# A change to a kernel

A Trainium2 kernel in raw Bass. Each change is traced through the code before it is run; then its result is given, and at the end why.

## The inputs

From the reference program:

~~~python
D_MODEL = 1024
BATCH = 1
SEQ = 256
DEPTH = 2
GRID_W = 64
CTX_LEN = 256
EPS = 1e-6
ROPE_BASE = 10000.0
F32 = jnp.float32
ML_HEADS = 4
ML_QK = 128
ML_V = 256
ML_CHUNK = 64
ML_QKW = ML_HEADS * ML_QK
ML_W = ML_HEADS * ML_V
SSD_HEADS = 16
SSD_P = 64
SSD_N = 64
SSD_GROUPS = 2
SSD_HPG = SSD_HEADS // SSD_GROUPS
SSD_CONV = 5
SSD_CHUNK = 64
SSD_W = SSD_HEADS * SSD_P
SSD_GN = SSD_GROUPS * SSD_N
SSD_XBC = SSD_W + 2 * SSD_GN
MLA_HEADS = 8
MLA_NOPE = 64
MLA_ROPE = 32
MLA_V = 64
MLA_Q_RANK = 384
MLA_KV_RANK = 256
MLA_SCALE = (MLA_NOPE + MLA_ROPE) ** -0.5
Q_BLOCK = 128
RW_HEADS = 16
RW_N = 64
RW_DECAY_RANK = 64
RW_A_RANK = 64
RW_GATE_RANK = 128
RW_W = RW_HEADS * RW_N
N_EXPERTS = 16
N_GROUPS = 4
EXPERTS_PER_GROUP = N_EXPERTS // N_GROUPS
TOP_K = 2
EXPERT_FF = 512
AB_SPLITS = (ML_QKW, ML_QKW, ML_W, ML_W, 2 * ML_HEADS, 2 * ML_HEADS, SSD_W, SSD_XBC, 2 * SSD_HEADS)
AB_IN = sum(AB_SPLITS)
AB_OUT = ML_W + SSD_W
MLA_IN = sum(MLA_SPLITS)
RW_IN = sum(RW_SPLITS)
~~~

The reference program's inputs, by name, type and shape:

~~~text
x: float32 [1, 256, 1024]
c: float32 [1, 1024]
ctx: float32 [1, 256, 1024]
c_ctx: float32 [1024]
w_mod: float32 [2, 1024, 6144]
b_mod: float32 [2, 6144]
norm_g: float32 [2, 4, 1024]
ab_w_in: float32 [1, 1024, 5424]
ab_w_out: float32 [1, 2048, 1024]
ml_i_bias: float32 [1, 2, 4]
ml_f_bias: float32 [1, 2, 4]
ml_norm: float32 [1, 1024]
ssd_conv_w: float32 [1, 5, 1280]
ssd_conv_b: float32 [1, 1280]
ssd_dt_bias: float32 [1, 2, 16]
ssd_a_log: float32 [1, 2, 16]
ssd_d: float32 [1, 16]
ssd_norm: float32 [1, 1024]
cd_w_in: float32 [1, 1024, 4128]
cd_w_out: float32 [1, 1536, 1024]
mla_qn: float32 [1, 384]
mla_w_uq: float32 [1, 384, 768]
mla_kvn: float32 [1, 256]
mla_w_ukv: float32 [1, 256, 1024]
rw_mu: float32 [1, 3456]
rw_w0: float32 [1, 2, 1024]
rw_w2: float32 [1, 2, 64, 1024]
rw_a0: float32 [1, 2, 1024]
rw_a2: float32 [1, 2, 64, 1024]
rw_g2: float32 [1, 128, 1024]
rw_kk: float32 [1, 1024]
rw_ka: float32 [1, 1024]
rw_rk: float32 [1, 16, 64]
rw_ln: float32 [1, 1024]
router_w: float32 [1024, 16]
router_bias: float32 [16]
exp_w_gate: float32 [2, 16, 1024, 512]
exp_w_up: float32 [2, 16, 1024, 512]
exp_w_down: float32 [2, 16, 512, 1024]
sh_w_gate: float32 [2, 1024, 512]
sh_w_up: float32 [2, 1024, 512]
sh_w_down: float32 [2, 512, 1024]
~~~

## The kernel

This version passes the check below. Parts that the changes do not touch are left out, as marked.

~~~python
from contextlib import ExitStack
import numpy as np
import concourse.bass as bass
from concourse import mybir
F32 = mybir.dt.float32
F32R = mybir.dt.float32r
ALU = mybir.AluOpType
ACT = mybir.ActivationFunctionType
AX = mybir.AxisListType
P = 128
D = 1024
KD = D // P
NC_, NL = 256, 256
T = NC_ + NL
TT = T // P
# ... lines 16 to 24 left out
L = 64
# ... lines 26 to 30 left out
BLOCK = 32
# ... lines 32 to 43 left out
NVT = -(-NVEC // P)
# ... lines 45 to 48 left out
def constants():
# ... lines 50 to 69 left out
    one = np.ones((P, 2, 8, L), np.float32)
# ... lines 71 to 73 left out
    rows = NL // 64
# ... lines 75 to 90 left out
    def tick(self, *labels):
        self.n += 1
        for label in map(self.steps.name, labels):
            self.steps.new[label] = [self.name, self.n]
        return 1
    def step(self, ins, *labels):
        ins.then_inc(self.sem, self.tick(*labels))
        self.e.wait_ge(self.sem, self.n)
        return ins
    def wait_ge(self, sem, value):
        if sem is not None and self.waited.get(id(sem), 0) < value:
            self.waited[id(sem)] = value
            self.e.wait_ge(sem, value)
def program(nc, A, out, known):
    steps = Steps(known)
    with ExitStack() as ctx:
        def sb(name, shape):
            return ctx.enter_context(nc.sbuf_tensor(name, shape, F32))
        def semaphore(name):
            return ctx.enter_context(nc.semaphore(name))
        pe_done, act_done = semaphore("tensor_steps_done"), semaphore("scalar_steps_done")
        dve_done, pool_done = semaphore("vector_steps_done"), semaphore("gpsimd_steps_done")
# ... lines 113 to 115 left out
        def at(label):
            name, value = steps.known.get(steps.name(label), (None, 0))
            return done.get(name), value
# ... lines 119 to 123 left out
        y_stored, y_gathered = [semaphore(f"y_stored_{i}") for i in range(2)], [semaphore(f"y_gathered_{i}") for i in range(TT)]
# ... lines 125 to 130 left out
        ident, ones, blockones = sb("ident", [P, P]), sb("ones", [P, P]), sb("blockones", [P, P])
# ... lines 132 to 145 left out
        y_sorted = nc.dram_tensor("y_sorted", (n_slots - BLOCK, D), F32, kind="Internal").ap()
# ... lines 147 to 157 left out
        banks = ctx.enter_context(nc.psum_tensor("banks", [P, 8, 512], F32))
        ps = [banks[:, i, :] for i in range(8)]
        def region(at, *shape, rows=P):
            n = int(np.prod(shape))
            assert at + n <= 35000
            return shaped(arena[0:rows, at:at + n], shape)
# ... lines 164 to 271 left out
        def mms(o, pairs, first=True, last=True):
# ... lines 273 to 277 left out
        def vmul(o, a, b):
            return nc.vector.tensor_tensor(o, a, b, ALU.mult)
        def vadd(o, a, b):
            return nc.vector.tensor_tensor(o, a, b, ALU.add)
# ... lines 282 to 290 left out
        class Norm:
# ... lines 292 to 305 left out
            def sum_quarters(self, k, quarters=range(4), first=None, last=None):
                first, last = k == 0 if first is None else first, k == self.n - 1 if last is None else last
# ... lines 308 to 341 left out
        def load_all():
            xin = region(0, TT, D)
            rows = region(4096, NVT, P)
# ... lines 345 to 447 left out
        def modulation():
            rows = region(30000, 4, 512)
# ... lines 450 to 589 left out
        def parts_of(j):
            key, _ = split_jobs[j]
            high, low = rooms_of_parts[key[0] == "z"][j % 2]
# ... lines 593 to 604 left out
        def split_low(j, *also):
            high, low = parts_of(j)
# ... lines 607 to 615 left out
        def project_gates():
            def pe_():
# ... lines 618 to 622 left out
                for j in range(N_GATE_JOBS):
                    o = bank("pg", 1 + j)
                    high, low = parts_of(j)
# ... lines 626 to 717 left out
        def project_rest():
# ... lines 719 to 723 left out
            columns = ps[7]
# ... lines 725 to 746 left out
            def convolution():
                for f in range(10):
                    o = halves_of(slots[:, f % 2, :])
                    if f >= 2:
                        dve.wait_ge(*at(("conv silu", f - 2)))
# ... lines 752 to 757 left out
            def dve_():
# ... lines 759 to 761 left out
                dve.wait_ge(*at("columns"))
                nc.vector.tensor_copy(a_cols[:, 64:128], columns[:, 0:64]).then_inc(dve_done, dve.tick())
                nc.vector.tensor_scalar(a_cols[:, 128:384], columns[:, 64:320], -1.0, None, ALU.mult).then_inc(dve_done, dve.tick())
                nc.vector.tensor_copy(a_cols[:, 384:576], columns[:, 320:512]).then_inc(dve_done, dve.tick())
                dve.wait_ge(*at(("turned", 0, 11)))
# ... lines 767 to 769 left out
            def turn_rows():
                pe.wait_ge(*at("g rows"))
                pe.wait_ge(*at("B rows"))
                pe.wait_ge(*at("em rows"))
# ... lines 774 to 782 left out
                m.then_inc(pe_done, pe.tick("columns"))
            jobs = [(key, f) for key in ("q", "k", ("v", 0), ("v", 1), ("o", 0), ("o", 1), ("z", 0), ("z", 1)) for f in range(4)]
            def pe_():
                for j, (key, f) in enumerate(jobs):
                    J = N_GATE_JOBS + j
                    high, low = parts_of(J)
                    pe.wait_ge(*at(("w low", J)))
# ... lines 790 to 819 left out
            def act_():
# ... lines 821 to 837 left out
                for j, (key, f) in enumerate(jobs):
                    if j == 4:
                        for e in range(2):
                            act.wait_ge(*at(("m", e)))
                            nc.scalar.activation(a_em[:, e], a_em[:, e], ACT.Exp, scale=-1.0).then_inc(act_done, act.tick("em rows"))
                        soft_act(tmp32, "dt")
                    if j == 22:
                        act.wait_ge(*at(("conv silu", 9)))
# ... lines 846 to 852 left out
                    if f == 1:
                        if j > 3:
                            act.wait_ge(*at(("turned", 0, 3 + j // 4)))
                        copy_row(0, 4 + j // 4, ps[5], scratch[:])
                    if 12 <= j < 22:
                        t = j - 12
                        act.wait_ge(*at(("conv", t, CONV - 1)))
                        nc.scalar.activation(xs(t, 0, T), halves_of(slots[:, t % 2, :]), ACT.Silu).then_inc(act_done, act.tick(("conv silu", t)))
# ... lines 861 to 864 left out
        def exponent_tiles(it, d, n_rows, row, rows_d, off_bank, diag_bank):
# ... lines 866 to 868 left out
            nc.tensor.matmul(diag_bank, ident[:], a_mask[:, d], start=False, stop=True).then_inc(pe_done, pe.tick(("expo", it)))
# ... lines 870 to 882 left out
        def mlstm():
# ... lines 884 to 897 left out
            def pe_():
# ... lines 899 to 906 left out
                def exponents(it):
# ... lines 908 to 912 left out
                    nc.tensor.matmul(ps[3], ident[0:8, row:row + 1].to_broadcast([8, P]), a_negm[:, d], start=True, stop=True).then_inc(
# ... lines 914 to 930 left out
            def act_():
# ... lines 932 to 939 left out
                for it in range(n):
                    hd, d = head(it)
                    for i, t in enumerate(tile_order[d]):
# ... lines 943 to 945 left out
                        if d == 0:
                            act.wait_ge(*at(("inv", at_)))
                            nc.scalar.activation(token_tile(it, t), tile_bank(it, i)[:, 0:MLV], ACT.Copy, scale=head_inv[:, at_:at_ + 1]).then_inc(
# ... lines 949 to 955 left out
            def dve_():
                def mask(it):
# ... lines 958 to 960 left out
                    vadd(ps[4], ps[3], a_mask[:, it % 2]).then_inc(dve_done, dve.tick(("masked", it)))
                def weights_row(it, i):
# ... lines 963 to 966 left out
                    for c0, c1 in spans:
                        e = a_e[:, it % 2, s, c0:c1]
                        vmul(e, e, qk_cols(s, c0, c1)).then_inc(dve_done, dve.tick(("sD", it, s)))
                def finish_tile(it, i):
# ... lines 971 to 977 left out
                    if d == 1:
                        o = token_tile(it, t)
                        dve.wait_ge(*at(("tile out", 4 * (it - 1) + t)))
                        nc.vector.scalar_tensor_tensor(o, tile_bank(it, i)[:, 0:MLV], inv, o, ALU.mult, ALU.add).then_inc(
# ... lines 982 to 999 left out
        def mlstm_out():
# ... lines 1001 to 1004 left out
            def pe_():
                beside.pe_first(3)
                for k in range(8):
# ... lines 1008 to 1014 left out
                    m.then_inc(pe_done, pe.tick(("h turned", k)))
                beside.pe_rest(3)
            def act_():
                nc.scalar.activation(head_sums, head_sums, ACT.Sqrt, bias=epsc[:], scale=1.0 / MLV).then_inc(act_done, act.tick("head roots"))
                act.wait_ge(*at("head inverses"))
                for j in range(1, 16, 2):
                    x, inv = head_tile(j)
                    nc.scalar.activation(x, x, ACT.Copy, scale=inv).then_inc(act_done, act.tick(("normed", j)))
                beside.act_()
            def dve_():
# ... lines 1025 to 1029 left out
                for k in range(8):
                    dve.wait_ge(*at(("h turned", k)))
# ... lines 1032 to 1071 left out
        def ssd():
# ... lines 1073 to 1112 left out
            def dve_():
                def mask(it):
# ... lines 1115 to 1118 left out
                    vadd(masked[:, it % 2], ps[it % 4], a_mask[:, it % 2]).then_inc(dve_done, dve.tick(("masked", it)))
# ... lines 1120 to 1134 left out
            def read_pair(p):
# ... lines 1136 to 1140 left out
                vmul(z, z, x).then_inc(dve_done, dve.tick())
            block(pe_, act_, dve_)
        mix_high, mix_low = parts_region(0, 16, T), parts_region(8192, 16, T)
        def ssd_norm():
# ... lines 1145 to 1152 left out
            def split_mix_high(k):
                nc.scalar.activation(mix_high[:, k, :], a_oz[:, k, :], ACT.Copy).then_inc(act_done, act.tick(("mix high", k)))
# ... lines 1155 to 1165 left out
            def split_mix_low(k):
                dve.wait_ge(*at(("mix high", k)))
# ... lines 1168 to 1182 left out
        def out_projection(l, mix, kt, c0, y, w_at, norm_y):
# ... lines 1184 to 1189 left out
            def pe_():
                for t in range(16):
                    j, q = divmod(t, 4)
                    pe.wait_ge(*at(("w low", t)))
                    for f in range(2):
                        c = slice(f * P, (f + 1) * P)
                        pairs = []
                        for k in range(kq):
                            pe.wait_ge(*at(("mix low", q * kq + k)))
# ... lines 1199 to 1210 left out
            def act_():
                def split_high(t):
# ... lines 1213 to 1215 left out
                    nc.scalar.activation(w_high[:, t % 2], landed(t), ACT.Copy).then_inc(act_done, act.tick(("w high", t)))
                split_high(0)
                split_high(1)
                for k in range(8, kt):
                    nc.scalar.activation(mix_high[:, k, :], mix[:, k, :], ACT.Copy).then_inc(act_done, act.tick(("mix high", k)))
# ... lines 1221 to 1229 left out
            def pool_():
                for t in range(16):
                    pool.wait_ge(*at(("w high", t)))
                    nc.gpsimd.tensor_tensor(w_low[:, t % 2], landed(t), whole(w_high[:, t % 2]), ALU.subtract).then_inc(pool_done, pool.tick(("w low", t), *((let_go(("out", l, t // 4)),) if t % 4 == 3 else ())))
            def dve_():
                for k in range(8, kt):
                    dve.wait_ge(*at(("mix high", k)))
                    vsub(mix_low[:, k, :], mix[:, k, :], whole(mix_high[:, k, :])).then_inc(dve_done, dve.tick(("mix low", k)))
# ... lines 1238 to 1241 left out
        def out_projection_whole(l, mix, kt, c0, y, norm_y):
            n = T - c0
            def pe_():
                for j in range(8):
                    w = weights(("out", l, j // 2))
                    c = slice(P * (j % 2), P * (j % 2) + P)
# ... lines 1248 to 1253 left out
            def act_():
                for j in range(0, 8, 2):
                    act.wait_ge(*at(("op", j)))
                    nc.scalar.activation(y[:, j, c0:T], ps[j][:, 0:n], ACT.Copy).then_inc(act_done, act.tick(("op", "read", j)))
                    act.wait_ge(*at(("op", "read", j)))
                    norm_y.square(act, j, y[:, j, c0:T])
            def dve_():
                for j in range(1, 8, 2):
                    dve.wait_ge(*at(("op", j)))
                    dve.step(nc.vector.tensor_copy(y[:, j, c0:T], ps[j][:, 0:n]), ("op", "read", j))
                    norm_y.square(dve, j, y[:, j, c0:T])
# ... lines 1265 to 1272 stand in the diff
        m_rw, m_bias, m_logit_parts = region(16800, KD, 32), region(8544, NE), region(17056, T)
# ... lines 1274 to 1280 stand in the diff
        m_yg = region(10424, TT, 2, D)
        rooms = region(22712, 3 * SLOT), region(10424, 3 * SLOT)
        half_landed = [[semaphore(f"gate_up_half_{h}_landed_{i}") for i in range(3)] for h in range(2)]
        down_landed = [semaphore(f"down_landed_{i}") for i in range(3)]
        loads_before = [0, 0, 0]
        moe_blocks_before, x_pairs_before = [0], [0]
        def moe_block(l, c0, next_norm=None):
            n, nt, nb = T - c0, (T - c0) // P, n_blocks(l)
            in_place = [len(range(p, nb, 3)) for p in range(3)]
            first_of = [sum(in_place[:p]) for p in range(3)]
            ng = (nb + 1) // 2
            y0, x0, w0 = moe_blocks_before[0], x_pairs_before[0], list(loads_before)
            moe_blocks_before[0] += nb
# ... lines 1294 to 1301 left out
            def rows_of(i):
                return slice(block_of(i) * BLOCK, block_of(i) * BLOCK + BLOCK)
# ... lines 1304 to 1308 left out
            over = m_t[:, 512:512 + NE * (n // BLOCK - 1)].rearrange("p (e j) -> p e j", e=NE)
# ... lines 1310 to 1312 left out
            sums, roots = m_t[:, 1600:1600 + nt], m_t[:, 1604:1604 + nt]
            aff, sel, rank, mask, weight, gates, slot1, late = range(8)
            lower, number, block_no = m_rc[:, 0:16].rearrange("p (i j) -> p i j", i=4), m_rc[:, 16:32], m_rc[:, 32:80]
            limits, quarters = m_rc[:, 80:80 + n // BLOCK - 1], m_rc[:, 96:112]
# ... lines 1317 to 1319 left out
            def sp_():
# ... lines 1321 to 1324 left out
                def load_half(i, h, expert, **how):
                    p, k = i % 3, slice(4 * h, 4 * h + 4)
                    nc.sync.dma_start(expert_weights(p, 0)[:, k, :], of_expert("exp_w_gate", i, expert)[:, k, :], **how).then_inc(half_landed[h][p], 16)
                    nc.sync.dma_start(expert_weights(p, 1)[:, k, :], of_expert("exp_w_up", i, expert)[:, k, :], **how).then_inc(half_landed[h][p], 16)
# ... lines 1329 to 1344 left out
                for i in range(3, nb):
# ... lines 1346 to 1348 left out
                    sp.wait_ge(*at(("first half", i - 3)))
                    load_half(i, 0, expert, cond=new)
                    sp.wait_ge(*at(("gate up", i - 3)))
                    load_half(i, 1, expert, cond=new)
                    if i > 3:
                        sp.wait_ge(*at(("down", i - 4)))
                        load_down(i - 1, before, cond=before_new)
                    before, before_new = expert, new
                sp.wait_ge(*at(("down", nb - 4)))
                load_down(nb - 1, before, cond=before_new)
                if issued[0] < len(pieces):
                    sp.wait_ge(*at(("down", max(range(2, nb, 3)))))
# ... lines 1361 to 1368 left out
            def pe_():
# ... lines 1370 to 1373 left out
                for j in range(2 * nt):
# ... lines 1375 to 1379 left out
                    t, half = divmod(j, 2)
                    if j >= 5:
                        pe.wait_ge(*at(("tokens out", j - 5)))
                    for i in range(4):
                        m = nc.tensor.transpose(ps[1 + j % 5][:, i * P:(i + 1) * P],
                                                m_v[:, 4 * half + i, c0 + t * P:c0 + (t + 1) * P], ident[:])
# ... lines 1386 to 1400 left out
                for f in range(4):
                    if f == 3:
                        pe.wait_ge(*at(("shared silu", 0)))
                    shared_rows(1, f, ps[3 + f], "u")
                w = weights(("sh", l, 2))
                for d in range(2 * nt):
                    t, half = divmod(d, 2)
                    if d == 0:
                        for k in range(4):
                            pe.wait_ge(*at(("shared hidden", k)))
                    if d >= 5:
                        pe.wait_ge(*at(("shared out", d - 5)))
                    if d == 2 * nt - 1:
                        turn_x(0)
                    last = d == 2 * nt - 1
                    mms(ps[2 + d % 5], [(m_silu[:, k, t * P:(t + 1) * P], w[:, k, 512 * half:512 * half + 512]) for k in range(4)]).then_inc(
                        pe_done, pe.tick(("shared d", d), *(("shared down", let_go(("sh", l, 2))) if last else ())))
                for i in range(nb + 1):
# ... lines 1419 to 1425 stand in the diff
                        turn_x(i // 2 + 1)
                    if i > 0:
                        down(i - 1)
                    if l == 1 and i in turns_at:
                        turn_h(turns_at.index(i))
                    if l == 1 and i == nb - 2:
                        gain_rows()
                for t in range(nt if l == 0 else 0):
                    pe.wait_ge(*at(("y scaled", t)))
                    for k in range(KD):
                        at_ = 256 * (k % 2) + P * (t % 2)
                        m = nc.tensor.transpose(ps[4 * (t // 2) + k // 2][:, at_:at_ + P], m_ysh[:, t, k * P:(k + 1) * P], ident[:])
                    m.then_inc(pe_done, pe.tick(("y turned", t)))
                if next_norm:
                    for i in range(2 * KD):
                        s, k = divmod(i, KD)
# ... lines 1442 to 1445 left out
            def turn_h(j):
                t, half = divmod(j, 2)
                if j >= 2:
                    pe.wait_ge(*at(("h row", j - 2)))
                for i in range(4):
                    m = nc.tensor.transpose(ps[5 + half][:, i * P:(i + 1) * P], h[:, 4 * half + i, c0 + t * P:c0 + (t + 1) * P], ident[:])
                m.then_inc(pe_done, pe.tick(("h turned", j)))
            def gain_rows():
                for half in range(2):
                    pe.wait_ge(*at(("h row", 2 + half)))
                    for i in range(4):
                        k = 4 * half + i
                        m = nc.tensor.matmul(ps[5 + half][:, i * P:(i + 1) * P], moda[:, 3, k, 1:2].to_broadcast([P, P]), ident[:],
# ... lines 1459 to 1463 left out
                    o = ps[7][:, t * NE:(t + 1) * NE]
                    mms(o, [(m_before, flat16[mask][:, t, :])] + [(ones[:], flat16[mask][:, s, :]) for s in range(t)])
                mms(ps[7][:, 64:64 + NE], [(ones[:], flat16[mask][:, s, :]) for s in range(nt)]).then_inc(pe_done, pe.tick("positions"))
            def turn_x(g):
                pe.wait_ge(x_landed[(x0 + g) % 2], 32 * ((x0 + g) // 2 + 1))
                pe.wait_ge(*at("positions used"))
                pe.wait_ge(*at(("x out", g - 1)))
                for k in range(KD):
                    m = nc.tensor.transpose(ps[7][:, k * 64:(k + 1) * 64], m_x[0:64, g % 2, k * P:(k + 1) * P], ident[0:64, 0:64])
                m.then_inc(pe_done, pe.tick(("x turned", g)))
            def gate_up(i, part):
                p, g, o = i % 3, i // 2, ps[i % 2]
# ... lines 1476 to 1509 stand in the diff
                nc.scalar.activation(m_logit_parts[:, 0:n], ps[0][:, 0:n], ACT.Copy).then_inc(act_done, act.tick("parts out"))
                act.wait_ge(*at("logits"))
                nc.scalar.activation(t16[aff], ps[7][:, 0:NE * nt].rearrange("p (t g e) -> p t g e", t=nt, g=4), ACT.Sigmoid).then_inc(act_done, act.tick("affinities"))
                for j in range(2 * nt):
                    act.wait_ge(*at(("tokens", j)))
                    nc.scalar.activation(m_vtok[:, j // 2, 512 * (j % 2):512 * (j % 2) + 512], ps[1 + j % 5], ACT.Copy).then_inc(act_done, act.tick(("tokens out", j)))
                for f in range(4):
                    act.wait_ge(*at(("g", f)))
                    nc.scalar.activation(m_silu[:, f, 0:n], ps[(6, 0, 1, 2)[f]][:, 0:n], ACT.Silu).then_inc(act_done, act.tick(("shared silu", f)))
                def load_x(g):
                    for j in range(2):
                        nc.scalar.dma_start(m_x[BLOCK * j:BLOCK * j + BLOCK, g % 2, :], x_sorted[rows_of(min(2 * g + j, nb - 1)), :]).then_inc(
# ... lines 1522 to 1528 stand in the diff
                    act.wait_ge(*at(("gate up", 2 * g - 3)))
                    nc.scalar.activation(m_xt[:, g % 2].rearrange("p k t -> p (k t)"), ps[7], ACT.Copy).then_inc(act_done, act.tick(("x out", g)))
                act.wait_ge(rows_scattered, 32 * (TT + nt if l else TT))
                act.wait_ge(*at(("u", 3)))
                load_x(0)
                load_x(1)
                act.wait_ge(*at("tables used"))
                x_out(0)
                load_x(2)
# ... lines 1538 to 1552 stand in the diff
                        nc.scalar.activation(m_htok[:, j // 2, 512 * (j % 2):512 * (j % 2) + 512], ps[5 + j % 2], ACT.Copy).then_inc(
                            act_done, act.tick(("h row", j)))
                if l == 1:
                    for half in range(2):
                        act.wait_ge(*at(("gain row", half)))
                        nc.scalar.activation(m_gain[:, 512 * half:512 * half + 512], ps[5 + half], ACT.Copy).then_inc(
                            act_done, act.tick(("gain", half)))
                for t in range(nt):
                    act.wait_ge(*at(("y", t)))
                    nc.scalar.activation(m_squares[l][:, t, :], m_ysh[:, t, :], ACT.Square, accum_out=sums[:, t:t + 1]).then_inc(act_done, act.tick(("y squared", t)))
                    act.wait_ge(*at(("y squared", t)))
                    nc.scalar.activation(roots[:, t:t + 1], sums[:, t:t + 1], ACT.Sqrt, bias=epsc[:], scale=1.0 / D).then_inc(act_done, act.tick(("y root", t)))
                if next_norm:
                    for i in range(2 * KD):
                        s, k = divmod(i, KD)
                        act.wait_ge(*at(("h", s, k)))
                        next_norm.square(act, i, h[:, k, 256 * s:256 * s + 256])
            def rank_of(x, out, a, tag):
# ... lines 1571 to 1576 left out
                dve.step(vmul(e_, e_, lower.unsqueeze(1).to_broadcast([P, a, 4, 4])))
                dve.step(vadd(g_, g_, e_))
                dve.step(v.tensor_reduce(out, g_, AX.X, ALU.add))
            def route_masks():
                v = nc.vector
                dve.wait_ge(*at("affinities"))
                dve.step(vadd(flat16[sel], flat16[aff], m_bias.unsqueeze(1).to_broadcast([P, nt, NE])))
# ... lines 1584 to 1587 left out
                dve.step(vmul(flat16[late], flat16[mask], flat16[sel]))
                dve.step(v.tensor_reduce(pair_sum, t16[late], AX.X, ALU.add))
                rank_of(pair_sum, group_rank, nt, "group")
                dve.step(v.tensor_scalar(group_rank, group_rank, 1.0, None, ALU.is_lt))
                dve.step(vmul(t16[mask], t16[mask], group_rank.unsqueeze(3).to_broadcast([P, nt, 4, 4])), "mask")
# ... lines 1593 to 1596 left out
            def route_slots():
# ... lines 1598 to 1602 left out
                J = n // BLOCK - 1
                dve.step(v.tensor_tensor(over, count.unsqueeze(2).to_broadcast([P, NE, J]),
                                         limits.unsqueeze(1).to_broadcast([P, NE, J]), ALU.is_gt))
                dve.step(v.tensor_reduce(more, over, AX.X, ALU.add))
                dve.step(v.tensor_tensor_scan(upto, ones[:, 0:NE], more, 0.0, ALU.mult, ALU.add))
                dve.step(vadd(upto, upto, number))
                dve.step(vsub(start, upto, more))
                dve.step(v.tensor_scalar(start, start, float(BLOCK), 1.0, ALU.mult, ALU.add))
                dve.step(v.tensor_tensor(flat16[late], pos, start.unsqueeze(1).to_broadcast([P, nt, NE]), ALU.add), "positions used")
                dve.step(vmul(flat16[slot1], flat16[late], flat16[mask]))
                a, s, b = slot_rows[:, :, 0:1], tiny[:, 9, :, 0:1], slot_rows[:, :, 1:2]
                dve.step(v.tensor_reduce(a, flat16[slot1], AX.X, ALU.max))
                dve.step(v.tensor_reduce(s, flat16[slot1], AX.X, ALU.add))
                dve.step(vsub(b, s, a))
                dve.step(v.tensor_scalar(slots[:, 0:nt, :], slot_rows, -1.0, None, ALU.add), "slots")
                used, expert, new = block_row[:, 0, :], block_row[:, 0, :], block_row[:, 1, :]
                dve.step(v.tensor_scalar(end, upto, 1.0, None, ALU.add))
# ... lines 1620 to 1622 left out
                dve.step(v.tensor_reduce(expert, by_block, AX.X, ALU.add))
# ... lines 1624 to 1627 left out
                for i, x in ((0, a), (1, b)):
                    dve.step(v.tensor_tensor(flat16[late], flat16[slot1], x.to_broadcast([P, nt, NE]), ALU.is_equal))
                    dve.step(vmul(flat16[late], flat16[late], flat16[gates]))
                    dve.step(v.tensor_reduce(slot_gates[:, 0:nt, i:i + 1], flat16[late], AX.X, ALU.add), "tables used")
            def dve_():
                one = nc.vector.scalar_tensor_tensor
                route_masks()
                route_slots()
                for f in range(4):
                    dve.wait_ge(*at(("shared silu", f)))
                    dve.wait_ge(*at(("u", f)))
                    t_ = m_silu[:, f, 0:n]
                    vmul(t_, ps[3 + f][:, 0:n], t_).then_inc(dve_done, dve.tick(("shared hidden", f)))
                dve.wait_ge(rows_scattered, 32 * (TT + nt if l else TT))
# ... lines 1642 to 1662 stand in the diff
                        scale_of(1, a)
                for t in range(nt):
                    y = m_ysh[:, t, :]
                    dve.wait_ge(y_gathered[t], 32 * (l + 1) if t < 2 else 32)
                    for a in range(2):
                        dve.step(one(y, m_yg[:, t, a, :], slot_gates[:, t, a:a + 1], y, ALU.mult, ALU.add), ("y", t))
                if l == 1:
# ... lines 1670 to 1675 left out
                for s, c, ci in segments(c0):
                    dve.wait_ge(*at(("y turned", ci.stop // P - 1)))
                    for k in range(KD):
                        y = ps[4 * (ci.start // 256) + k // 2][:, 256 * (k % 2):256 * (k % 2) + 256]
                        one(h[:, k, c], y, moda[:, 3, k, s:s + 1], h[:, k, c], ALU.mult, ALU.add).then_inc(dve_done, dve.tick("h", ("h", s, k)))
# ... lines 1681 to 1683 left out
            def finish_rows():
# ... lines 1685 to 1687 left out
                for t in range(nt):
                    dve.wait_ge(*at(("y", t)))
                    vmul(o[:, t, 0, :], m_ysh[:, t, :], m_gain).then_inc(dve_done, dve.tick(("y gained", t)))
                    dve.wait_ge(*at(("y root", t)))
                    dve.step(nc.vector.reciprocal(roots[:, t:t + 1], roots[:, t:t + 1]), ("y gained", t))
                    for half in range(2):
                        c = slice(512 * half, 512 * half + 512)
                        one(o[:, t, 0, c], o[:, t, 0, c], roots[:, t:t + 1], m_htok[:, t, c], ALU.mult, ALU.add).then_inc(
                            dve_done, dve.tick(("out", t, half)))
            def pool_():
# ... lines 1698 to 1705 left out
                for i in range(2):
                    s = y0 + nb - 1 - i
                    pool.wait_ge(y_stored[s % 2], 16 * (s // 2 + 1))
# ... lines 1709 to 1741 left out
        def project_mla():
# ... lines 1743 to 1766 left out
            def act_():
                for f in range(3):
                    act.wait_ge(*at(("q", f)))
                    nc.scalar.activation(n_q[:, f, :], ps[f][:, 0:NL], ACT.Copy).then_inc(act_done, act.tick(("q copied", f)))
# ... lines 1771 to 1775 left out
            def dve_():
# ... lines 1777 to 1783 left out
                vmul(n_kr[r, 0, lat], ps[5][r, lat], b_rope[r, 0, :]).then_inc(dve_done, dve.tick())
                dve.step(vmul(n_kr[r, 1, lat], ps[5][r2, lat], b_rope[r2, 1, :]))
                vadd(n_kr[r, 0, lat], n_kr[r, 0, lat], n_kr[r, 1, lat]).then_inc(dve_done, dve.tick())
# ... lines 1787 to 1812 left out
        def attention_heads():
# ... lines 1814 to 1816 left out
            def pe_():
                for pair in range(AH // 2):
# ... lines 1819 to 1822 left out
                    pe.wait_ge(*at(("k read", 2 * pair - 4)))
                    pe.wait_ge(*at(("k read", 2 * pair - 3)))
# ... lines 1825 to 1828 left out
                    m.then_inc(pe_done, pe.tick(("k", pair)))
# ... lines 1830 to 1832 left out
            def dve_():
                one = nc.vector.scalar_tensor_tensor
                for hd in range(AH):
# ... lines 1836 to 1840 left out
                    vadd(n_qh[r, hd, :], n_qh[r, hd, :], t).then_inc(dve_done, dve.tick())
            def act_():
                for hd in range(AH):
                    act.wait_ge(*at(("k", hd // 2)))
                    rows = slice(64 * (hd % 2), 64 * (hd % 2) + 64)
                    nc.scalar.activation(n_kh[0:64, hd, :], ps[4 + hd // 2 % 2][rows, :], ACT.Copy).then_inc(act_done, act.tick(("k read", hd)))
                for tt in range(TT):
                    act.wait_ge(*at(("v", tt)))
                    nc.scalar.activation(n_vt[:, tt, :], ps[6 + tt % 2], ACT.Copy).then_inc(act_done, act.tick(("v read", tt)))
# ... lines 1850 to 1853 left out
        def attention():
# ... lines 1855 to 1858 left out
            def pe_():
# ... lines 1860 to 1863 left out
                def turn(j):
# ... lines 1865 to 1868 left out
                    m.then_inc(pe_done, pe.tick(("turned", j)))
                def outputs(g):
                    pair, jt = divmod(g, 2)
                    for i in range(2):
                        pe.wait_ge(*at(("PT", 2 * g + i)))
                    if jt == 0:
                        pe.wait_ge(*at(("att read", pair - 2)))
# ... lines 1876 to 1890 left out
            def dve_():
                def most(j):
                    dve.wait_ge(*at(("scores", j)))
                    nc.vector.tensor_reduce(neg[:, j:j + 1], ps[j % 2], AX.X, ALU.max, negate=True).then_inc(dve_done, dve.tick(("max", j)))
# ... lines 1895 to 1904 left out
            def read(pair):
                dve.wait_ge(*at(("O", 2 * pair + 1)))
                nc.vector.tensor_copy(b_att[:, pair, :], ps[4 + pair % 2][:, 0:NL]).then_inc(dve_done, dve.tick(("att read", pair)))
            def act_():
                def exponential(j):
                    act.wait_ge(*at(("max", j)))
                    act.wait_ge(*at(("turned", j - 2)))
# ... lines 1912 to 1914 left out
                for j in range(n):
                    if j + 1 < n:
                        exponential(j + 1)
                    act.wait_ge(*at(("turned", j)))
                    act.wait_ge(*at(("O", j // 2 - 2)))
                    nc.scalar.activation(n_pt[:, j % 4, :], ps[2 + j % 2], ACT.Copy).then_inc(act_done, act.tick(("PT", j)))
            block(pe_, act_, dve_)
        def project_rwkv():
# ... lines 1923 to 1931 left out
            def pe_():
                pe.wait_ge(*at(("u low", KD - 1)))
                for j, (_, _, dst, _) in enumerate(jobs):
                    c0 = T - dst.shape[-1]
                    pe.wait_ge(*at(("w low", j)))
# ... lines 1937 to 1944 left out
            def pool_():
                nc.gpsimd.memset(raw[:, :, :, 0:1], 0.0).then_inc(pool_done, pool.tick("pads"))
                nc.gpsimd.memset(raw[:, :, :, 257:258], 0.0).then_inc(pool_done, pool.tick("pads"))
                for j, (key, f, _, _) in enumerate(jobs):
                    pool.wait_ge(*at(("w high", j)))
                    last = f == (2 if key == "low" else 3)
                    nc.gpsimd.tensor_tensor(w_low[:, j % 2], landed(j), whole(w_high[:, j % 2]), ALU.subtract).then_inc(pool_done, pool.tick(("w low", j), *((let_go(key),) if last else ())))
            def act_():
                def split_high(j):
# ... lines 1954 to 1956 left out
                    nc.scalar.activation(w_high[:, j % 2], landed(j), ACT.Copy).then_inc(act_done, act.tick(("w high", j)))
                split_high(0)
                split_high(1)
                for k in range(KD):
                    nc.scalar.activation(u_high[:, k, :], b_u[:, k, :], ACT.Copy).then_inc(act_done, act.tick(("u high", k)))
                for j, (_, _, dst, _) in enumerate(jobs):
# ... lines 1963 to 1967 left out
                    nc.scalar.activation(raw[:, j % 2, s, 1:257], ps[j % 8].rearrange("p (s t) -> p s t", s=2)[:, s],
                                                  ACT.Copy).then_inc(act_done, act.tick(("rw", "read", j)))
# ... lines 1970 to 1972 left out
            def dve_():
                for k in range(KD):
                    dve.wait_ge(*at(("u high", k)))
                    vsub(u_low[:, k, :], b_u[:, k, :], whole(u_high[:, k, :])).then_inc(dve_done, dve.tick(("u low", k)))
# ... lines 1977 to 2003 left out
        def key_norms():
# ... lines 2005 to 2022 left out
            def dve_():
# ... lines 2024 to 2032 left out
                nc.vector.tensor_scalar(ka1, vec[:, VEC["rw_ka"]:VEC["rw_ka"] + 8], -1.0, 1.0, ALU.mult, ALU.add).then_inc(dve_done, dve.tick())
# ... lines 2034 to 2041 left out
            def at(i):
                a = 512 * i
                flat = arena[:, 24064 + a:24064 + a + 8 * L] if d == 0 else ringflat[:, a:a + 8 * L]
                return flat.rearrange("p (h t) -> p h t", t=L)
# ... lines 2046 to 2065 left out
        def rwkv_round(n, main, front):
# ... lines 2067 to 2076 left out
            def view(d, n_):
# ... lines 2078 to 2080 left out
                pair = banks[:, 4 * d + i:4 * d + i + 2, :].rearrange("p b (h s t) -> p (b h) s t", s=2, t=L)
# ... lines 2082 to 2090 left out
            def pe_round():
# ... lines 2092 to 2106 left out
                def head(n_, pairs, d, p, hf):
                    for q, (a, b) in enumerate(pairs):
                        rows = half(d, hf, a)
# ... lines 2110 to 2118 left out
                def both_wide(n_, a, b, left, right):
                    for p in range(8):
                        for d, hf in four:
                            rows = half(d, hf, a)
# ... lines 2123 to 2125 left out
                def each_wide(n_, a, b, left, right, d):
                    for p in range(8):
                        for hf in range(2):
                            rows = half(d, hf, a)
# ... lines 2130 to 2137 left out
                def turned(n_, x):
                    for p in range(8):
                        for d, hf in four:
                            rows = slice(64 * hf, 64 * hf + 64)
                            m = nc.tensor.matmul(view(d, n_)[half(d, hf, n_), p, :], x[d][rows, p, :], ident[rows, rows], start=True, stop=True)
                    m.then_inc(pe_done, pe.tick((n, n_ + " product", 0), (n, n_ + " product", 1)))
                def low_rank(n_, w, x):
                    for p in range(8):
                        for d, hf in ((0, 0), (1, 1), (0, 1), (1, 0)):
                            rows, c = slice(64 * d, 64 * d + 64), first_column(next_seg, j, d)
# ... lines 2148 to 2572 left out
~~~

## The check

Each version is built for the chip and then run in the instruction-level simulator with its race detector on. The run must end, and the outputs must be finite and agree with the reference within bounds. A version can fail by a data race, a semaphore race, a deadlock, NaN or inf, wrong values, a read of memory that it has not written, or a refusal by the build. The simulator fills memory that was never written with NaN and refuses most reads of bytes that still belong to an earlier tile.

## Change 1, to the kernel above

~~~diff
--- before.py
+++ after.py
@@ -1265,8 +1265,8 @@
             block(pe_, act_, dve_, last=("out", l, 3))
         m_v = region(0, KD, T)
         m_x = region(0, 2, D)
-        m_yout = region(2048, 2, 256)
-        m_sil, m_hid = region(3072, 256), region(3584, 256)
+        m_yout = region(2048, 2, 512)
+        m_raw, m_odd = region(3072, 512), region(3584, 512)
         m_squares = region(0, TT, D), region(14520, 2, D)
         m_ysh = region(4096, TT, D)
         m_before, m_rc = region(8192, P), region(8320, 112)
@@ -1274,7 +1274,8 @@
         m_t = region(8560, 1608)
         m_table = region(10168, 96).bitcast(mybir.dt.uint32)
         m_xt = region(8560, 2, KD, 2 * BLOCK)
-        m_th = region(9584, 2, 2, 2 * BLOCK)
+        m_th = region(9584, 2, 4, BLOCK)
+        m_gate, m_up = region(9840, 4, BLOCK), region(9968, 4, BLOCK)
         m_vtok = region(4096, TT, D)
         m_htok, m_gain = region(6144, 2, D), region(0, D)
         m_silu = region(18616, 4, T)
@@ -1419,7 +1420,7 @@
                     if i < nb:
                         gate_up(i, 0)
                     if i > 0:
-                        turn_hidden(i - 1)
+                        turn_gate_up(i - 1)
                     if i < nb:
                         gate_up(i, 1)
                     if i % 2 == 0 and i // 2 + 1 < ng:
@@ -1476,34 +1477,36 @@
                 pe.wait_ge(half_landed[part][p], 32 * (w0[p] + i // 3 + 1))
                 if part == 0:
                     pe.wait_ge(*at(("x out", g)))
-                    pe.wait_ge(*at(("hidden", i - 2)))
+                    pe.wait_ge(*at(("low columns out", i - 2)))
+                    pe.wait_ge(*at(("high columns out", i - 2)))
                 up, gate = expert_weights(p, 1), expert_weights(p, 0)
-                for k in range(4 * part, 4 * part + 4):
-                    x = m_xt[:, g % 2, k, BLOCK * (i % 2):BLOCK * (i % 2) + BLOCK]
-                    for half in range(2):
-                        c, r = slice(256 * half, 256 * half + 256), BLOCK * half
-                        nc.tensor.matmul(o[r:r + BLOCK, 0:256], x, up[:, k, c], start=k == 0, stop=k == KD - 1)
-                        m = nc.tensor.matmul(o[64 + r:64 + r + BLOCK, 0:256], x, gate[:, k, c], start=k == 0, stop=k == KD - 1)
+                for pair in range(2 * part, 2 * part + 2):
+                    for first_row, w in ((0, up), (64, gate)):
+                        for odd in range(2):
+                            k, r = 2 * pair + odd, first_row + BLOCK * odd
+                            x = m_xt[:, g % 2, k, BLOCK * (i % 2):BLOCK * (i % 2) + BLOCK]
+                            m = nc.tensor.matmul(o[r:r + BLOCK, :], x, w[:, k, :], start=pair == 0, stop=pair == 3)
                 m.then_inc(pe_done, pe.tick(("gate up" if part else "first half", i)))
-            def turn_hidden(i):
-                pe.wait_ge(*at(("hidden", i)))
+            def turn_gate_up(i):
+                pe.wait_ge(*at(("low columns out", i)))
+                pe.wait_ge(*at(("high columns out", i)))
                 pe.wait_ge(*at(("shared out", 2 * nt - 1)))
-                pe.wait_ge(*at(("hidden out", i - 1)))
-                for c in range(2):
-                    m = nc.tensor.transpose(ps[2][:, c * 64:(c + 1) * 64], m_hid[0:64, c * P:(c + 1) * P], ident[0:64, 0:64])
-                m.then_inc(pe_done, pe.tick(("hidden turned", i)))
+                pe.wait_ge(*at(("up sum", i - 1)))
+                for c in range(4):
+                    m = nc.tensor.transpose(ps[2][:, c * P:(c + 1) * P], m_raw[:, c * P:(c + 1) * P], ident[:])
+                m.then_inc(pe_done, pe.tick(("gate up turned", i)))
             def down(i):
                 p = i % 3
-                pe.wait_ge(*at(("hidden out", i)))
+                pe.wait_ge(*at(("hidden", i)))
                 pe.wait_ge(*at(("y out", i - 2)))
                 pe.wait_ge(down_landed[p], 16 * (w0[p] + i // 3 + 1))
                 w = expert_weights(p, 2)
-                for k in range(4):
-                    half, c = divmod(k, 2)
-                    x = m_th[:, i % 2, c, BLOCK * half:BLOCK * half + BLOCK]
-                    for q in range(4):
-                        m = nc.tensor.matmul(ps[3 + i % 2][BLOCK * q:BLOCK * q + BLOCK, 0:256], x, w[:, k, 256 * q:256 * q + 256],
-                                             start=k == 0, stop=k == 3)
+                for pair in range(2):
+                    for odd in range(2):
+                        for half in range(2):
+                            k, r = 2 * pair + odd, 64 * odd + BLOCK * half
+                            m = nc.tensor.matmul(ps[3 + i % 2][r:r + BLOCK, :], m_th[:, i % 2, k, :], w[:, k, 512 * half:512 * half + 512],
+                                                 start=pair == 0, stop=pair == 1)
                 m.then_inc(pe_done, pe.tick(("down", i)))
             def act_():
                 act.wait_ge(*at("logit parts"))
@@ -1522,7 +1525,7 @@
                             x_landed[(x0 + g) % 2], 16)
                 def store_y(i):
                     act.wait_ge(*at(("y out", i)))
-                    nc.scalar.dma_start(y_sorted[rows_of(i), :].rearrange("r (q c) -> q r c", q=4), m_yout[:, i % 2, :]).then_inc(
+                    nc.scalar.dma_start(y_sorted[rows_of(i), :].rearrange("r (q c) -> q r c", q=2), m_yout[0:64, i % 2, :]).then_inc(
                         y_stored[(y0 + i) % 2], 16)
                 def x_out(g):
                     act.wait_ge(*at(("x turned", g)))
@@ -1538,15 +1541,21 @@
                 for i in range(nb + 2):
                     if i >= 2:
                         store_y(i - 2)
+                    if 0 < i <= nb:
+                        act.wait_ge(*at(("gate sum", i - 1)))
+                        nc.scalar.activation(m_gate, m_gate, ACT.Silu).then_inc(act_done, act.tick(("silu", i - 1)))
                     if i < nb:
                         act.wait_ge(*at(("gate up", i)))
-                        act.wait_ge(*at(("hidden", i - 1)))
-                        nc.scalar.activation(m_sil[0:64, :], ps[i % 2][64:P, 0:256], ACT.Silu).then_inc(act_done, act.tick(("silu", i)))
+                        nc.scalar.activation(m_raw[:, 0:256], ps[i % 2][:, 0:256], ACT.Copy).then_inc(act_done, act.tick(("low columns out", i)))
                     g = i // 2 + 1
                     if i % 2 == 0 and g < ng:
                         x_out(g)
                         if g + 2 < ng:
                             load_x(g + 2)
+                    if 0 < i <= nb:
+                        act.wait_ge(*at(("down", i - 1)))
+                        act.wait_ge(*at(("y out", i - 2)))
+                        nc.scalar.activation(m_odd[0:64, :], ps[3 + (i - 1) % 2][64:P, :], ACT.Copy).then_inc(act_done, act.tick(("odd rows out", i - 1)))
                     if l == 1 and i - 1 in turns_at:
                         j = turns_at.index(i - 1)
                         act.wait_ge(*at(("h turned", j)))
@@ -1642,21 +1651,24 @@
                 for d in range(2 * nt):
                     dve.wait_ge(*at(("shared d", d)))
                     nc.vector.tensor_copy(m_ysh[:, d // 2, 512 * (d % 2):512 * (d % 2) + 512], ps[2 + d % 5]).then_inc(dve_done, dve.tick(("shared out", d)))
+                turned = ps[2].rearrange("p (c r t) -> p c r t", c=4, r=4)
                 for i in range(nb + 1):
                     if i > 0:
-                        dve.wait_ge(*at(("hidden turned", i - 1)))
+                        dve.wait_ge(*at(("gate up turned", i - 1)))
+                        vadd(m_gate, turned[:, :, 2, :], turned[:, :, 3, :]).then_inc(dve_done, dve.tick(("gate sum", i - 1)))
+                        dve.step(vadd(m_up, turned[:, :, 0, :], turned[:, :, 1, :]), ("up sum", i - 1))
+                        dve.wait_ge(*at(("silu", i - 1)))
                         dve.wait_ge(*at(("down", i - 3)))
-                        nc.vector.tensor_copy(m_th[:, (i - 1) % 2].rearrange("p k t -> p (k t)"), ps[2][:, 0:128]).then_inc(dve_done, dve.tick(("hidden out", i - 1)))
+                        vmul(m_th[:, (i - 1) % 2], m_up, m_gate).then_inc(dve_done, dve.tick(("hidden", i - 1)))
                     if i < nb:
-                        dve.wait_ge(*at(("silu", i)))
-                        dve.wait_ge(*at(("hidden turned", i - 1)))
-                        vmul(m_hid[0:64, :], ps[i % 2][0:64, 0:256], m_sil[0:64, :]).then_inc(dve_done, dve.tick(("hidden", i)))
+                        dve.wait_ge(*at(("gate up", i)))
+                        nc.vector.tensor_copy(m_raw[:, 256:512], ps[i % 2][:, 256:512]).then_inc(dve_done, dve.tick(("high columns out", i)))
                     if i > 0:
-                        dve.wait_ge(*at(("down", i - 1)))
+                        dve.wait_ge(*at(("odd rows out", i - 1)))
                         s = y0 + i - 1
                         if i >= 3:
                             dve.wait_ge(y_stored[s % 2], 16 * (s // 2))
-                        nc.vector.tensor_copy(m_yout[:, (i - 1) % 2, :], ps[3 + (i - 1) % 2][:, 0:256]).then_inc(dve_done, dve.tick(("y out", i - 1)))
+                        vadd(m_yout[0:64, (i - 1) % 2, :], ps[3 + (i - 1) % 2][0:64, :], m_odd[0:64, :]).then_inc(dve_done, dve.tick(("y out", i - 1)))
                 if l == 0:
                     dve.step(nc.vector.tensor_copy(mod[:, 24:32], moda[:, 0]))
                     for a in range(3):
~~~

### Trace

1. Hunks in order.
- Regions: `m_yout` becomes [2,512] at 2048. `m_raw` (3072) and `m_odd` (3584) replace `m_sil` and `m_hid`.
- `m_th` becomes [2,4,32] at 9584. `m_gate` (9840) and `m_up` (9968) are new.
- PE loop: `turn_hidden` becomes `turn_gate_up`.
- `gate_up`: 512-column products in four 32-row strips of `ps[i % 2]`. The wait on `("hidden", i - 2)` becomes two waits on "columns out".
- `turn_gate_up`: four 128x128 transposes into `ps[2]`.
- `down`: even and odd k in separate strips of `ps[3 + i % 2]`.
- `store_y`: 64 partitions, `q=2`.
- ACT loop: in-place Silu of `m_gate`, a low-column copy, and an odd-row copy.
- DVE loop: gate sum, up sum, hidden product, high-column copy, and y as a sum.

2. Regions in arena columns. `m_x` is 0..2048, `m_yout` 2048..3072, `m_raw` 3072..3584, `m_odd` 3584..4096, and `m_ysh` starts at 4096. `m_xt` is 8560..9584, `m_th` 9584..9840, `m_gate` 9840..9968, `m_up` 9968..10096. `sums` starts at 8560+1600 = 10160, so it is clear of them. The new pair covers `m_t[:, 1280:1536]`; the lines placing `slot_gates` and `by_block` are left out, so no fault is claimed there. `m_v` (0..4096) is read by PE before the first `gate_up`, so `m_raw` and `m_odd` overwrite it only afterwards.

3. Are the accumulation groups in `gate_up` sound? Part 0 has pairs 0 and 1, so k = 0..3; part 1 has k = 4..7, matching the two half loads. At pair 0 the starts land on rows 0, 32, 64 and 96, one per quadrant. The Trainium skill's PSUM page gives a zero region of the bank times the written quadrants, so no start clears another group. Each output row holds 512 fp32, exactly one bank. The layout is up even, up odd, gate even, gate odd, which `turned` reads as r = 0, 1, 2, 3. The arithmetic agrees.

4. `down`: strips are `64 * odd + BLOCK * half`, with k = 0 and 2 in the even strips, 1 and 3 in the odd ones. Starts at pair 0 again hit four distinct quadrants. `m_odd` takes rows 64..127 and the sum takes rows 0..63. The store maps partition 32q+r to row r, half q. `m_th[:, s, k, :]` is FF chunk k against `w[:, k]`. Correct.

5. Could the loops deadlock?
- i=0: PE does both halves of block 0, then `turn_x(1)`, which needs `("x out", 0)` from before the loop. ACT copies low 0 and does `x_out(1)`. DVE copies high 0.
- i=1: PE does `gate_up(1, 0)`, turns block 0, then part 1. DVE sums, ACT runs `silu` 0, DVE forms `hidden` 0, and PE's `down(0)` proceeds. ACT's odd copy follows, then `y out` 0.
- i=2: `gate_up(2, 0)` waits for low and high columns 0, already copied. `down(1)` has no older y wait. `x_out(2)` comes after `turn_x(2)`, which PE reaches before `down(1)`.
- i=nb: no new gate work; sums, Silu, down and y finish block nb-1. ACT stores it at nb+1.
No cycle appears.

6. SBUF reuse. For `m_raw`, ACT's copy i follows `("gate sum", i - 1)`, which follows the transposes of block i-1; DVE's copy follows `("gate up turned", i - 1)` itself. `m_gate` is rewritten by gate sum i only after `gate up turned` i. PE issued that after `down(i - 1)`, which waited for `("hidden", i - 1)`. `m_th` is protected by `("down", i - 3)`. `m_up` is read after `dve.step`. `m_odd` is rewritten after `("y out", i - 2)`. `m_yout` keeps its `y_stored` wait. All are ordered.

7. PSUM reuse. `ps[2]` is rewritten after `("up sum", i - 1)`, whose later DVE count also covers the gate sum. `ps[3 + i % 2]` is rewritten after `("y out", i - 2)`, which covers ACT's odd read because y waits for `odd rows out`. Bank `i % 2` waits for both column copies.

8. Are the two column copies ordered with each other? ACT does `act.wait_ge(*at(("gate up", i)))`, then reads `ps[i % 2][:, 0:256]` on all 128 partitions. DVE does `dve.wait_ge(*at(("gate up", i)))`, then reads `ps[i % 2][:, 256:512]`. At i=0 both address bank 0 and all four quadrants. Neither waits for the other's "columns out" label; only PE does. In a middle trip, i=4, ACT also has gate sum 3 and DVE has silu 3 behind it. After those, both still start from `gate up` 4. At i=nb-1 it is the same.

9. Do disjoint columns and reads on both sides excuse this? The skill's PSUM page says no: ScalarE-read with VectorE-read on one bank and quadrant collides, disjoint columns included, is not arbitrated, and can return wrong data. The old code avoided it, as DVE read the bank after `("silu", i)`. The new down path also keeps ACT before DVE. This is an unordered bank conflict from block 0 on.

10. DVE operands. `vadd(m_gate, turned[:, :, 2, :], turned[:, :, 3, :])` takes both tensor inputs from `ps[2]`, and so does the `m_up` sum. The same skill page allows one PSUM tensor input to a VectorE instruction and says the second is read as zeros with no error. Gate and up would lose their odd-k halves: finite, wrong values. A builder that enforces the rule would refuse it instead; the printed lines do not show such a check. The `y out` sum takes one PSUM and one SBUF input, both from partition 0, which is legal.

11. Weighing. Layout, groups, SBUF reuse and progress hold. Two faults stand: the ACT/DVE conflict at `gate up` 0, and the double PSUM operand reached at i=1. The conflict comes first in the run, with no wait separating the copies. The forecast is a PSUM bank conflict; a build refusal or wrong values from the two-PSUM sums is next likely. Uncertainty remains over how strictly read-against-read and the operand rule are enforced.

Verdict before the run: it fails with a data race (chance of passing: 25 in 100).

### Result

The version was refused by the build.

~~~text
AssertionError: tensor_tensor: in0 and in1 cannot both be in PSUM; an instruction reads at most one non-scalar input from PSUM (copy one to SBUF first)
  line 245, in block: @b.vector
  line 248, in _: dve_()
  line 1658, in dve_: vadd(m_gate, turned[:, :, 2, :], turned[:, :, 3, :]).then_inc(dve_done, dve.tick(("gate sum", i - 1)))
  line 281, in vadd: return nc.vector.tensor_tensor(o, a, b, ALU.add)
~~~

## Trying a fix

Step 10 found it: at line 1658 in0 and in1 are `turned` slices of `ps[2]`; the `m_up` sum repeats it. The repair needs one addend of each sum staged in SBUF. Steps 8 and 9's bank overlap needs DVE's copy after `("low columns out", i)`.

~~~diff
--- before.py
+++ after.py
@@ -1656,11 +1656,13 @@
                     if i > 0:
                         dve.wait_ge(*at(("gate up turned", i - 1)))
-                        vadd(m_gate, turned[:, :, 2, :], turned[:, :, 3, :]).then_inc(dve_done, dve.tick(("gate sum", i - 1)))
-                        dve.step(vadd(m_up, turned[:, :, 0, :], turned[:, :, 1, :]), ("up sum", i - 1))
+                        nc.vector.tensor_copy(m_gate, turned[:, :, 3, :]).then_inc(dve_done, dve.tick())
+                        dve.step(nc.vector.tensor_copy(m_up, turned[:, :, 1, :]))
+                        vadd(m_gate, turned[:, :, 2, :], m_gate).then_inc(dve_done, dve.tick(("gate sum", i - 1)))
+                        dve.step(vadd(m_up, turned[:, :, 0, :], m_up), ("up sum", i - 1))
                         dve.wait_ge(*at(("silu", i - 1)))
                         dve.wait_ge(*at(("down", i - 3)))
                         vmul(m_th[:, (i - 1) % 2], m_up, m_gate).then_inc(dve_done, dve.tick(("hidden", i - 1)))
                     if i < nb:
-                        dve.wait_ge(*at(("gate up", i)))
+                        dve.wait_ge(*at(("low columns out", i)))
                         nc.vector.tensor_copy(m_raw[:, 256:512], ps[i % 2][:, 256:512]).then_inc(dve_done, dve.tick(("high columns out", i)))
                     if i > 0:
~~~

Each sum now reads one PSUM and one SBUF operand, and `dve.step` completes both copies before the sums. DVE's high-column copy follows ACT's read of the bank; ACT needs only `("gate sum", i - 1)` first, so no cycle forms. The earlier `m_gate` and `m_up` readers finish before `("gate up turned", i)`. The main risk is a left-out region overlapping arena columns 9840 to 10096, such as `slot_gates`. A pass is more likely than not. Chance of passing: 74 in 100.

The patched version passed the check.

The run confirms that the build accepts the copied operands and that the results agree; the patched version was not run on a chip. The patch cures the fault. The wait on `("low columns out", i)` gives up the overlap of the two column copies, and no run tested it alone. "ACT needs only `("gate sum", i - 1)` first" is false: it also waits for `("gate up", i)` and, in `store_y`, `("y out", i - 2)`. Neither of these needs DVE's high-column copy of block i, so the added wait still closes no cycle. The `slot_gates` risk was a guess at left-out lines.

## Why change 1 failed

A `tensor_tensor` may read at most one non-scalar input from PSUM; the builder asserts it, and the Trainium skill's PSUM page gives the same rule for VectorE. Before the change, `vmul(m_hid[0:64, :], ps[i % 2][0:64, 0:256], m_sil[0:64, :])` kept it, since `m_sil` was in SBUF, and the turned data was read by a one-input `tensor_copy`.

The trace in hindsight. Step 10 found the exact call and the exact rule, then left a refusal as a mere alternative because "the printed lines do not show such a check". Step 11 went wrong: "The conflict comes first in the run" ranks by run order. An operand rule can be tested while the instruction is built, before anything runs, and both inputs plainly slice `ps[2]` on every call. The check's own list includes a refusal by the build, so an operand that the build refuses had to rank above any conflict in simulation. The trace did weigh that the builder might enforce this rule, but rated it only "next likely", which was too low.

The conflict of steps 8 and 9 stands by the skill's PSUM page: two unordered readers of `ps[i % 2]`. No run tested it, since the failing version was never built and the patched version orders DVE's copy after ACT's. Whether the check would have reported it stays open.

To carry over. When a change moves a VectorE instruction onto PSUM data, check the memory of every tensor input; pointer scalars do not count. Two PSUM tensor inputs are an operand fault, and for `tensor_tensor` the build reports it ahead of any race. Copying one addend to SBUF first, and waiting for that copy, keeps the same sum.
